# A change to a kernel

A Trainium2 kernel in Tile. Each change is traced through the code before it is run; then its result is given, and at the end why.

## The inputs

From the reference program:

~~~python
D_MODEL = 1024
BATCH = 1
SEQ = 1024
DEPTH = 1
GRID_W = 64
CTX_LEN = 256
LRU_WIDTH = 1280
LRU_BLOCKS = 16
LRU_BLOCK = LRU_WIDTH // LRU_BLOCKS
LRU_CONV = 4
LRU_C = 8.0
RWKV_HEAD = 64
RWKV_WIDTH = 1024
RWKV_HEADS = RWKV_WIDTH // RWKV_HEAD
LORA_W = 64
LORA_A = 64
LORA_G = 160
RWKV_IN = 3 * RWKV_WIDTH + 2 * LORA_W + 2 * LORA_A + LORA_G
N_IN = 2 * LRU_WIDTH + RWKV_IN + 2 * D_MODEL
D_FF = ((8 * D_MODEL // 3 + 255) // 256) * 256
RMS_EPS = 1e-6
GN_EPS = 64e-5
L2_EPS = 1e-12
kernel_name = 'hybrid_rglru_rwkv7_prefix_block'
~~~

## The kernel

This version passes the check below. Parts that the changes do not touch are left out, as marked.

~~~python
import math
from contextlib import ExitStack
import concourse.bass as bass
import concourse.tile as tile
from concourse import mybir
from concourse._compat import with_exitstack
F32 = mybir.dt.float32
F32R = mybir.dt.float32r
AF = mybir.ActivationFunctionType
ALU = mybir.AluOpType
AX = mybir.AxisListType
PSUM = bass.MemoryType.PSUM
DRAM = bass.MemoryType.DRAM
P = 128
D = 1024
KD = D // P
SEQ = 1024
CTX = 256
T = SEQ + CTX
GRID_W = 64
ROWS = SEQ // GRID_W
LRU = 1280
LBLK = 16
LB = 80
NH = 16
NU = 2 * NH
NSTEP = T // 32
DFF = 2816
KF = DFF // P
LORA_G2 = 32
C0 = math.exp(-0.5)
NEGC0 = -C0
RMS_EPS = 1e-6
GN_EPS = 64e-5
L2_EPS = 1e-12
SEGS = ((0, 512), (512, 512), (1024, 256))
UX0, UY0, R0, K0, V0, WD0, AD0, GD0, GL0, GR0 = 0, 10, 20, 28, 36, 44, 45, 46, 47, 55
NOSYNC = mybir.DependencyInfo(mybir.DependencyClass.NoSync, mybir.DependencyReason.DATA)
class Ctx:
    act_last = None
    def act(self, *a, **b):
        ins = self.nc.scalar.activation(*a, **b).ins
        if self.act_last is not None:
            self.tc.add_manual_dep(ins, self.act_last, NOSYNC, reason="table order")
        self.act_last = ins.name
def bcast(ap, axis, n):
    a = ap.unsqueeze(axis)
    shape = list(a.shape)
    shape[axis] = n
    return a.to_broadcast(shape)
def split(nc, hi, lo, src, eng=None):
    if eng is None:
        nc.scalar.copy(hi, src)
    else:
        eng.tensor_copy(hi, src)
    nc.vector.tensor_tensor(lo, src, hi.bitcast(F32), ALU.subtract)
def load_split(k, src, n, tag):
    nc = k.nc
    raw = k.wpool.tile([P, n], F32, name="wraw_" + tag, tag="wraw", bufs=k.wbufs[0])
    nc.sync.dma_start(raw, src)
    hi = k.wpool.tile([P, n], F32R, name="whi_" + tag, tag="whi", bufs=k.wbufs[1])
    lo = k.wpool.tile([P, n], F32R, name="wlo_" + tag, tag="wlo", bufs=k.wbufs[1])
    split(nc, hi, lo, raw)
    return hi, lo
def mm3(nc, out, wh, wl, xh, xl, first, last):
    nc.tensor.matmul(out, wh, xh, start=first, stop=False)
    nc.tensor.matmul(out, wh, xl, start=False, stop=False)
    nc.tensor.matmul(out, wl, xh, start=False, stop=last)
def rstd_all(k, pool, psum, src, n, tag, bufs=2):
    nc = k.nc
    sq = pool.tile([P, KD, n], F32, name="sq_" + tag, tag="sq", bufs=bufs)
    nc.scalar.activation(sq, src, AF.Square)
    ss = psum.tile([P, 512], F32, name="ss_" + tag, tag="ss", bufs=2)
    for kk in range(KD):
        nc.tensor.matmul(ss[:, 0:n], k.ones, sq[:, kk], start=(kk == 0), stop=(kk == KD - 1))
    rt = pool.tile([P, n], F32, name="rt_" + tag, tag="rt", bufs=2)
    nc.scalar.activation(rt, ss[:, 0:n], AF.Sqrt, bias=k.eps_rms, scale=1.0 / D)
    rs = pool.tile([P, n], F32, name="rs_" + tag, tag="rstd", bufs=5)
    nc.vector.reciprocal(rs, rt)
    return rs
def modulated(k, pool, src, rs, n, gs, sh, hi, lo, tag):
    nc = k.nc
    for kk in range(KD):
        t = pool.tile([P, n], F32, name=f"mt_{tag}_{kk}", tag="mt", bufs=4)
        nc.vector.scalar_tensor_tensor(t, src[:, kk], gs[:, kk:kk + 1], rs, ALU.mult, ALU.mult)
        nc.scalar.activation(hi[:, kk], t, AF.Identity, bias=sh[:, kk:kk + 1])
        nc.vector.scalar_tensor_tensor(lo[:, kk], t, sh[:, kk:kk + 1], hi[:, kk].bitcast(F32), ALU.add, ALU.subtract)
def adaln_pe(k, pool, psum, t, cs):
    nc = k.nc
    wm = pool.tile([P, 2, D], F32, name=f"wm{t}", tag="wm", bufs=2)
    nc.sync.dma_start(wm, k.A["w_mod"][t:t + 2].rearrange("t p f -> p t f"))
    ps = psum.tile([P, 2, 2], F32, name=f"psmod{t}", tag="psmod", bufs=2)
    for i in range(2):
        for kk in range(KD):
            nc.tensor.matmul(ps[:, i], wm[:, i, kk * P:(kk + 1) * P], k.csil[:, kk], start=(kk == 0), stop=(kk == KD - 1))
    nc.vector.tensor_tensor(k.modv[:, t:t + 2], ps, bcast(k.bmod[:, t:t + 2], 2, 2), ALU.add)
def adaln_dve(k, pool, csb, t, cs, n=2):
    nc = k.nc
    wm = pool.tile([P, n, D], F32, name=f"wmt{t}", tag="wmt", bufs=2 if n > 1 else 1)
    nc.sync.dma_start(wm, k.A["w_modT"][t - 8:t - 8 + n].rearrange("t p f -> p t f"))
    for i in range(n):
        for c in cs:
            scr = wm[:, i]
            if c < len(cs) - 1:
                scr = pool.tile([P, D], F32, name=f"scr{t}_{i}_{c}", tag="scr", bufs=1)
            nc.vector.scalar_tensor_tensor(scr, wm[:, i], 1.0, csb[:, c], ALU.mult, ALU.mult, accum_out=k.modv[:, t + i, c:c + 1])
    for c in cs:
        nc.vector.tensor_tensor(k.modv[:, t:t + n, c], k.modv[:, t:t + n, c], k.bmod[:, t:t + n], ALU.add)
def silu_rows(k, pool, n):
    csb = pool.tile([P, n, D], F32, name="csb")
    k.nc.sync.dma_start(csb, bcast(k.A["c_rows"][0:n], 0, P))
    k.nc.scalar.activation(csb, csb, AF.Silu)
    return csb
def small(k, name, shape, pool=None):
    t = (pool or k.cpool).tile(shape, F32, name="c_" + name)
    k.nc.sync.dma_start(t, k.A[name])
    return t
def phase0(k):
    nc, A = k.nc, k.A
# ... lines 120 to 122 left out
    k.ident = small(k, "ident", [P, P])
    k.gffn = small(k, "norm_ffn_g", [P, KD])
    k.gfin = small(k, "norm_final_g", [P, KD])
    k.ones = k.cpool.tile([P, P], F32, name="ones")
    nc.gpsimd.memset(k.ones, 1.0)
    k.eps_rms = k.cpool.tile([P, 1], F32, name="eps_rms")
    nc.gpsimd.memset(k.eps_rms, RMS_EPS)
    k.csil = k.cpool.tile([P, KD, 2], F32, name="csil")
    nc.scalar.activation(k.csil, cc, AF.Silu)
    k.modv = k.cpool.tile([P, 48, 2], F32, name="modv")
def phase0_h(k):
    nc, A = k.nc, k.A
    with k.tc.tile_pool(name="p0", bufs=1) as pool, k.tc.tile_pool(name="ps0", bufs=1, space=PSUM) as ps:
        csb = silu_rows(k, pool, 2)
        xs, rs = [], []
        for s in range(5):
            xt = pool.tile([P, KD, 256], F32, name=f"xt{s}")
# ... lines 140 to 146 left out
        gs = k.cpool.tile([P, 2, KD], F32, name="gs_mix")
        sh = k.cpool.tile([P, 2, KD], F32, name="sh_mix")
# ... lines 149 to 154 left out
def inproj(k, m, ps, has_ctx, mt=P, src=None):
    nc = k.nc
    src = k.A["w_in"][m] if src is None else src
    outs = [(ps.tile([P, 512], F32, name=f"pin{m}_{c}", tag="in", bufs=k.inbufs)[0:mt, 0:w], c, w) for c, w in SEGS[0:3 if has_ctx else 2]]
    for f in range(2):
        n = KD // 2 * mt
        raw = k.wpool.tile([P, n], F32, name=f"wraw{m}_{f}", tag="wraw", bufs=2)
        nc.sync.dma_start(raw, src[:, f * n:(f + 1) * n])
        hi = k.wpool.tile([P, n], F32R, name=f"whi{m}_{f}", tag="whi", bufs=2)
        lo = k.wpool.tile([P, n], F32R, name=f"wlo{m}_{f}", tag="wlo", bufs=2)
# ... lines 165 to 171 left out
def phase_ux(k):
    nc = k.nc
    k.inbufs = 3
    with k.tc.tile_pool(name="pux", bufs=1) as pool, k.tc.tile_pool(name="psux", bufs=2, space=PSUM) as ps, \
            k.tc.tile_pool(name="pl1", bufs=1) as k.lpool1, k.tc.tile_pool(name="plru", bufs=4) as lp:
# ... lines 177 to 180 left out
        for m in range(10):
            outs = inproj(k, UX0 + m, ps, True)
            u = pool.tile([P, T], F32, name=f"ux{m}", tag="ux")
# ... lines 184 to 191 left out
        fill = plain(k, pool, ps)
# ... lines 193 to 202 left out
        for _ in bg:
            pass
NFILL = 12
def plain(k, pool, ps, start=0):
    jobs = [(UY0 + i, k.uy_d, i) for i in range(10)]
    jobs += [(GL0 + i, k.gl_d, i) for i in range(8)] + [(GR0 + i, k.gr_d, i) for i in range(8)]
    for m, dst, i in jobs[start:]:
        for o, c, w in inproj(k, m, ps, False):
            u = pool.tile([P, 512], F32, name=f"ev{m}_{c}", tag="ev", bufs=1)
            k.nc.scalar.copy(u, o)
            k.nc.sync.dma_start(dst[i * P:(i + 1) * P, c:c + w], u)
        yield
def prio_next(k, g, off):
    with k.tc.high_priority(offset=off):
        next(g, None)
def lru_consts(k):
# ... lines 219 to 225 left out
    w = [k.lpool1.tile(n, F32, name=f"lt{i}") for i in range(5)]
# ... lines 227 to 239 left out
    k.cpos = k.lpool1.tile(n, F32, name="cpos")
    nc.vector.scalar_tensor_tensor(k.cpos, p, 2.0, ab, ALU.mult, ALU.add)
    nc.vector.tensor_scalar(k.cpos, k.cpos, 8.0, None, ALU.mult)
    k.cneg = k.lpool1.tile(n, F32, name="cneg")
    nc.vector.tensor_scalar(k.cneg, k.cpos, -1.0, None, ALU.mult)
UPAD = 3 + CTX + 3 + SEQ + 3
UQ = CTX + 3 + SEQ
LGB = (3, 4, 4, 6)
def lru_blocks(k, pool, ps):
    nc = k.nc
    ups = [k.lpool1.tile([LB, UPAD], F32, name=f"upad{i}") for i in range(2)]
# ... lines 251 to 254 left out
    def load(n):
        up = ups[n % 2]
        rows = slice(n * LB, (n + 1) * LB)
        nc.sync.dma_start(up[:, 3:3 + CTX], k.ux_d[rows, SEQ:T])
        nc.sync.dma_start(up[:, 6 + CTX:6 + CTX + SEQ], k.ux_d[rows, 0:SEQ])
        gw = pool.tile([LB, 2, 2, LB], F32, name=f"gw{n}", tag="gw", bufs=2)
        nc.sync.dma_start(gw, k.A["lru_w"][n])
        return up, gw
    def conv(n):
        up, gw = load(n)
        out = []
        for d in range(2):
            xc = pool.tile([LB, UQ], F32, name=f"lxc{n}_{d}", tag="lxc", bufs=LGB[3])
            tap = lambda j: up[:, j:j + UQ] if d == 0 else up[:, 6 - j:6 - j + UQ]
            nc.scalar.activation(xc, tap(3), AF.Identity, bias=k.lcb[:, n, d:d + 1], scale=k.lcw[:, n, d, 3:4])
            for j in range(3):
                nc.vector.scalar_tensor_tensor(xc, tap(j), k.lcw[:, n, d, j:j + 1], xc, ALU.mult, ALU.add)
            out.append([xc, gw])
        return out
# ... lines 274 to 278 left out
    for n in range(LBLK + 1):
# ... lines 280 to 283 left out
        if n < LBLK:
            gw = cur[0][1]
            sc = lambda v, d: v[:, n, d:d + 1]
            st = lambda nm, d, b: pool.tile([LB, UQ], F32, name=f"{nm}{n}_{d}", tag=nm, bufs=b)
            cur = [[cur[d][0], st("lg0", d, LGB[0]), st("lg1", d, LGB[1]), st("la", d, LGB[2])] for d in range(2)]
            for d in range(2):
                for g in range(2):
                    t = cur[d][1 + g]
                    for o, w in ((0, 1024), (1024, UQ - 1024)):
                        pg = ps.tile([LB, 1024], F32, name=f"pg{n}_{d}_{g}_{o}", tag="pg", bufs=2)
# ... lines 294 to 329 left out
def shift(k, pool, outs, m, mt, tag, bufs=1):
    nc = k.nc
    n = T if len(outs) == 3 else SEQ
    z = pool.tile([mt, n], F32, name=f"z{m}", tag=tag, bufs=bufs)
# ... lines 334 to 343 left out
def mu_consts(k):
    nc = k.nc
    k.mu = small(k, "mu", [P, 27, 2], k.hpool)
    k.mu2 = small(k, "mu2", [LORA_G2, 2], k.hpool)
    for n, mu, sh in (("cmu", k.mu, [P, 27]), ("cmu2", k.mu2, [LORA_G2, 1])):
        c = k.hpool.tile(sh, F32, name=n)
        flat = mu if len(mu.shape) == 3 else bcast(mu, 1, 1)
        nc.vector.tensor_reduce(c, flat, AX.X, ALU.add)
        nc.vector.tensor_scalar(c, c, -1.0, 1.0, ALU.mult, ALU.add)
        setattr(k, n, c)
def a2_consts(k):
    nc = k.nc
    k.blk2 = small(k, "blk2", [P, 2], k.c2pool)
    k.rkblk = small(k, "rkblk", [P, KD, 2], k.c2pool)
    k.kk_k = small(k, "rwkv_k_k", [P, KD], k.c2pool)
    k.ka = small(k, "rwkv_k_a", [P, KD], k.c2pool)
    k.ka1 = k.c2pool.tile([P, KD], F32, name="ka1")
    nc.vector.tensor_scalar(k.ka1, k.ka, -1.0, 1.0, ALU.mult, ALU.add)
    k.w0 = small(k, "rwkv_w0", [P, 2, KD], k.c2pool)
    k.a0 = small(k, "rwkv_a0", [P, 2, KD], k.c2pool)
def kk_norm(k, pool, ps, zk, j):
    nc = k.nc
    ss = ps.tile([P, 10, 2], F32, name=f"kss{j}", tag="aux")
    for o, n in SEGS:
        sq = pool.tile([P, 512], F32, name=f"ksq{j}_{o}", tag="ksq", bufs=2)
# ... lines 369 to 371 left out
    rt = pool.tile([P, 10, 2], F32, name=f"krt{j}", tag="krt", bufs=1)
    nc.scalar.activation(rt, ss, AF.Sqrt)
    nc.vector.tensor_scalar(rt, rt, L2_EPS, None, ALU.max)
    rr = pool.tile([P, 10, 2], F32, name=f"krr{j}", tag="krr", bufs=1)
    nc.vector.reciprocal(rr, rt)
    kk = pool.tile([P, T], F32, name=f"kk{j}", tag="kk", bufs=2)
    for o, n in SEGS:
        rx = pool.tile([P, 4, 2, 64], F32, name=f"krx{j}_{o}", tag="ksq", bufs=2)
        nc.scalar.copy(rx[:, 0:n // P], bcast(rr[:, o // P:o // P + n // P], 3, 64))
        pb = ps.tile([P, 512], F32, name=f"kpb{j}_{o}", tag="aux")
# ... lines 382 to 385 left out
def v_rows(k, pool, ps, zv, j):
    nc = k.nc
    for o, n in SEGS:
        nt = n // P
        vt = pool.tile([P, 4, P], F32, name=f"vt{j}_{o}", tag="vt")
        pv = ps.tile([P, 4, P], F32, name=f"pv{j}_{o}", tag="aux", bufs=1)
        for t in range(nt):
            nc.tensor.transpose(pv[:, t], zv[:, o + t * P:o + (t + 1) * P], k.ident)
        nc.scalar.copy(vt[:, 0:nt], pv[:, 0:nt])
        nc.sync.dma_start(k.v_d.rearrange("(t p) c -> p t c", p=P)[:, o // P:o // P + nt, j * P:(j + 1) * P], vt[:, 0:nt])
def step_of(d, c):
    lat = SEQ // 32
    c = c + 8 if c < lat else c - lat
    return c if d == 0 else (7 - c if c < 8 else 47 - c)
def steps(ap, d, c, n, by=1):
    a = step_of(d, c)
    return ap[a::(by if d == 0 else -by)][0:n]
WSEGS = ((1024, 0), (256, 512), (768,))
def wkv_operands(k, pool, ps, zr, zk, kk, j):
# ... lines 405 to 407 left out
    k.bc = pool.tile([P, 32, 16, 2], F32, name=f"bc{j}", tag="bc", bufs=1)
    def gates(o):
        sl = slice(o, o + n)
        Gs, as_ = [], []
        for d in range(2):
            G = k.gpad[d][k.gturn % 2]
            lo_, hi_ = (0, 64) if d == 0 else (1, 65)
            rs = slice(d * 64, d * 64 + 64)
            pz = ps.tile([P, 2, n], F32, name=f"pz{j}_{o}_{d}", tag="pz", bufs=1)
# ... lines 417 to 419 left out
            a = pool.tile([P, n], F32, name=f"av{j}_{o}_{d}", tag="av", bufs=4)
# ... lines 421 to 430 left out
    def operands(o, Gs, as_):
        lat = o < SEQ
        s0 = o // 64
        sl = slice(o, o + n)
        tl = lambda nm, d, b=4: pool.tile([P, n], F32, name=f"{nm}{j}_{o}_{d}", tag=nm, bufs=b)
        kds, kms = [], []
        for d in range(2):
# ... lines 438 to 441 left out
            em = pool.tile([P, 4, 65], F32, name=f"em{j}_{o}_{d}", tag="em", bufs=4)
# ... lines 443 to 448 left out
            kb = pool.tile([P, 4, 2, 2, 32], F32, name=f"kb{j}_{o}_{d}", tag="kb", bufs=3)
            kr = pool.tile([P, 4, 2, 2, 32], F32, name=f"kr{j}_{o}_{d}", tag="kr", bufs=3)
# ... lines 451 to 465 left out
            km = pool.tile([P, 4, 2, P], F32, name=f"km{j}_{o}_{d}", tag="km", bufs=2)
            pt = ps.tile([P, 4, P], F32, name=f"pkt{j}_{o}_{d}", tag="aux")
# ... lines 468 to 471 left out
        fl = lambda t, h, e, c: t[64 * h:64 * h + 64, e, c].rearrange("p x s -> p (x s)")
        pm = ps.tile([P, 2, 2, 4, 64], F32, name=f"pm{j}_{o}", tag="pm", bufs=1)
# ... lines 474 to 487 left out
        if lat:
            nc.gpsimd.tensor_tensor(kds[0], kds[0], kds[1], ALU.add)
            nc.gpsimd.tensor_tensor(kds[0], kds[0], zr[:, sl], ALU.mult)
            pbn = ps.tile([P, 2, 2], F32, name=f"pbn{j}_{o}", tag="aux")
# ... lines 492 to 499 left out
def wkv_inverse(k, pool, bc, j, ctx):
    nc = k.nc
    nm = f"{j}_{int(ctx)}"
    X = pool.tile([P, 32, 32], F32, name="X" + nm, tag="X", bufs=1)
    nc.gpsimd.memset(X, 0.0)
    nc.gpsimd.memset(X.rearrange("p a b -> p (a b)")[:, ::33], 1.0)
    bpt = pool.tile([P, 32, 32], F32, name="bp" + nm, tag="bp", bufs=1)
# ... lines 507 to 509 left out
    for t in range(31):
        m = 31 - t
        tmp = pool.tile([P, 256], F32, name=f"it{nm}_{t}", tag="itmp", bufs=1)
# ... lines 513 to 517 left out
    xo = pool.tile([P, 32, 32], F32, name="xo" + nm, tag="bp", bufs=1)
# ... lines 519 to 523 left out
        src = xo[32 * g:32 * g + 32]
# ... lines 525 to 532 left out
def phase_a2(k):
    nc = k.nc
    k.inbufs = 3
    with k.tc.tile_pool(name="pa2c", bufs=1) as cp, k.tc.tile_pool(name="pa2", bufs=2) as pool, \
            k.tc.tile_pool(name="psa2", bufs=2, space=PSUM) as ps:
        k.c2pool = cp
        a2_consts(k)
        k.pdec = cp.tile([P, 2, 20, KD], F32, name="pdec")
        k.reset = cp.tile([P, 261], F32, name="reset")
# ... lines 542 to 544 left out
        for d in range(2):
            g = [cp.tile([P, 4, 65], F32, name=f"gpad{d}_{i}") for i in range(2)]
# ... lines 547 to 549 left out
        k.msk = cp.tile([P, 2, 64], F32, name="msk")
        nc.sync.dma_start(k.msk, k.A["wkv_mask"])
        for n in ("w2", "a2"):
            t = cp.tile([P, D], F32, name="l" + n)
            nc.sync.dma_start(t, k.A["rwkv_" + n])
            setattr(k, n, t)
        k.bcc = cp.tile([P, 32, 4, 4, 2], F32, name="bcc")
# ... lines 557 to 560 left out
        for m, mt, src, dst in ((GD0, P, None, k.gd_d[0:P]), (28 + R0 - 1, LORA_G2, k.A["w_gd2"], k.gd_d[P:P + LORA_G2])):
# ... lines 562 to 564 left out
        fl = lambda b: b.rearrange("p t a b -> p t (a b)")
        invs = []
        def turn(n):
            for _ in range(n):
                while invs and next(invs[0], 0) == 0:
                    invs.pop(0)
        def prepare(j):
            zk = shift(k, pool, inproj(k, K0 + j, ps, True), K0 + j - R0, P, "zk", 2)
            zr = shift(k, pool, inproj(k, R0 + j, ps, False), j, P, "zr", 2)
            return zr, zk, kk_norm(k, pool, ps, zk, j)
        fill = plain(k, pool, ps, NFILL)
        nf, nd = 26 - NFILL, 0
# ... lines 577 to 593 left out
def interleave(main, nmain, bg, nbg):
    done = 0
    for i, _ in enumerate(main):
        while done < nbg * (i + 1) // nmain:
            prio_next(k, bg, 400)
            done += 1
    for _ in bg:
        pass
NRING = 3
ORDER = ([8, 9] + list(range(8)), [9, 8] + list(range(7, -1, -1)))
def wkv_setup(k):
    nc, bp = k.nc, k.bp
    z = lambda n, sh: bp.tile(sh, F32, name=n)
    k.skx = [z(f"skx{i}", [P, NU, P]) for i in range(NRING)]
    for i, t in enumerate(k.skx):
        (nc.vector.tensor_copy if i % 2 else nc.scalar.copy)(t[0:64, :, 0:64], bcast(k.ident[0:64, 0:64], 1, NU))
    k.xbd = [z(f"xbd{i}", [P, 8, 4, 32]) for i in range(2)]
    for t in k.xbd:
        nc.gpsimd.memset(t, 0.0)
    k.pb = z("pb", [64, 2, 2, 20, KD])
    nc.sync.dma_start(k.pb.rearrange("p h d e j -> p h (d e j)"), k.pd_d.rearrange("(h p) f -> p h f", p=64))
    k.xc = {}
    k.tvu = None
def chunk(s, d):
    return ORDER[d][s // 4], (s % 4 if d == 0 else 3 - s % 4)
def pair(ap, i0, i1):
    return ap[i0:i1 + 1:i1 - i0] if i1 > i0 else ap[i0::i1 - i0][0:2]
def chunk_id(s, d):
    b, c = chunk(s, d)
    return 4 * b + c
def new_tvu(k, s):
    nc = k.nc
    ts = []
    src = pair(k.v_d.rearrange("(c s) f -> c s f", s=32), chunk_id(s, 0), chunk_id(s, 1))
    for a in range(2):
        t = k.bpool.tile([P, 2, 8, 64], F32, name=f"tvu{s}_{a}", tag=f"tvu{a}", bufs=2)
        nc.sync.dma_start(t[64:96].rearrange("p d h i -> p d (h i)"), src[:, :, a * 512:a * 512 + 512].rearrange("d s f -> s d f"))
        ts.append(t)
    return ts
def wkv_load(k, s):
    nc = k.nc
    sk = k.skx[s % NRING]
    if s % 4 == 0:
        xc = k.bpool.tile([P, 4, 2, 4, 32], F32, name=f"xc{s}", tag="xc", bufs=2)
        nc.sync.dma_start(xc.rearrange("p n a v t -> p (n a v t)"), k.x_d[:, s:s + 4].rearrange("p s f -> p (s f)"))
        k.xc[s // 4] = xc
    nc.sync.dma_start(sk[0:64, :, 64:P], k.kr_d[s])
    nc.sync.dma_start(sk[64:P].rearrange("p u f -> p (u f)"), k.kbm_d[s].rearrange("r u f -> r (u f)"))
def wkv_chain(k, s):
    nc, pool, ps = k.nc, k.bpool, k.psb
    lat = s >= 8
    if k.tvu is None:
        k.tvu = new_tvu(k, s)
        for t in k.tvu:
            nc.vector.memset(t[0:64], 0.0)
    tvu = k.tvu
    sk = k.skx[s % NRING]
    nxt = new_tvu(k, s + 1) if s + 1 < NSTEP else None
    xb = k.xbd[s % 2]
    for g in range(4):
        gr = slice(32 * g, 32 * g + 32)
        nc.gpsimd.tensor_copy(xb[gr, :, g], k.xc[s // 4][gr, s % 4].rearrange("p a v t -> p (a v) t"))
    unit = lambda a, d, i: d * NH + a * 8 + i
    ru, rs = [], []
    for a in range(2):
        t = ps.tile([P, 2, 4, 64], F32, name=f"ru{s}_{a}", tag="ru", bufs=2)
        for g in range(4):
            for v in range(4):
                i = (g % 2) * 4 + v
                nc.tensor.matmul(t[32 * g:32 * g + 32, 0, v], sk[0:96, unit(a, g // 2, i), 96:P], tvu[a][0:96, g // 2, i], start=True, stop=True)
        r = pool.tile([P, 4, 64], F32, name=f"rs{s}_{a}", tag="rs", bufs=2)
        nc.scalar.copy(r, t[:, 0])
        ru.append(t)
        rs.append(r)
    yield
    for a in range(2):
        for v in range(4):
            nc.tensor.matmul(ru[a][:, 1, v], xb[:, a * 4 + v].rearrange("p a b -> p (a b)"), rs[a][:, v], start=True, stop=True)
        for g in range(4):
            gr = slice(32 * g, 32 * g + 32)
            h0 = (g % 2) * 4
            (nc.scalar.copy if g % 2 else nc.vector.tensor_copy)(tvu[a][96:P, g // 2, h0:h0 + 4], ru[a][gr, 1])
    yield
    m = slice(0, 96 if lat else 64)
    ys = pool.tile([96, 2, D], F32, name=f"ys{s}", tag="ys", bufs=2) if lat else None
    for a in range(2):
        for d in range(2):
            b, c = chunk(s, d)
            py = ps.tile([P, 8, 64], F32, name=f"py{s}_{a}_{d}", tag="py", bufs=3)
            for i in range(8):
                nc.tensor.matmul(py[m, i], sk[:, unit(a, d, i), m], tvu[a][:, d, i], start=True, stop=True)
            if nxt is not None:
                nt = nxt[a][0:64, d]
                if s % 2 == 0:
                    nc.scalar.copy(nt, py[0:64])
                else:
                    b1, c1 = chunk(s + 1, d)
                    pv = k.pb[:, :, d, b1 * 2 + c1 // 2, a * 4:a * 4 + 4].rearrange("p h j -> p j h")
                    nc.vector.tensor_tensor(nt.rearrange("p (j h) i -> p j h i", h=2), py[0:64].rearrange("p (j h) i -> p j h i", h=2), bcast(pv, 3, 64), ALU.mult)
            if lat:
                nc.scalar.copy(ys[64:96, d, a * 512:a * 512 + 512], py[64:96].rearrange("p v i -> p (v i)"))
        yield
    if lat:
        yd = pair(k.y_d.rearrange("d (c s) f -> (d c) s f", s=32), chunk_id(s, 0), 32 + chunk_id(s, 1))
        nc.sync.dma_start(yd.rearrange("d s f -> s d f"), ys[64:96])
    k.tvu = nxt
def lru_out(k, pool, ps):
    nc, A = k.nc, k.A
    for q in range(2):
        sl = slice(q * 512, q * 512 + 512)
        hs = []
        for i in range(10):
            r = slice(i * P, (i + 1) * P)
            h = pool.tile([P, 512], F32, name=f"lh{q}_{i}", tag="lh", bufs=2)
            u = pool.tile([P, 512], F32, name=f"lu{q}_{i}", tag="lu", bufs=2)
            nc.sync.dma_start(h, k.lru_d[r, sl])
            nc.sync.dma_start(u, k.uy_d[r, sl])
            k.act(u, u, AF.Gelu_apprx_tanh)
            nc.vector.tensor_tensor(h, h, u, ALU.mult)
            hi = pool.tile([P, 512], F32R, name=f"lhi{q}_{i}", tag="lhi", bufs=10)
            lo = pool.tile([P, 512], F32R, name=f"llo{q}_{i}", tag="llo", bufs=10)
            split(nc, hi, lo, h)
            hs.append((hi, lo))
        yield
        for o in range(KD):
            raw = pool.tile([P, 10 * P], F32, name=f"olr{q}_{o}", tag="olr", bufs=1)
            nc.sync.dma_start(raw, A["w_o_lru"][o])
            whi = pool.tile([P, 10 * P], F32R, name=f"olh{q}_{o}", tag="olh", bufs=2)
            wlo = pool.tile([P, 10 * P], F32R, name=f"oll{q}_{o}", tag="oll", bufs=2)
            split(nc, whi, wlo, raw)
            g = pool.tile([P, 512], F32, name=f"olg{q}_{o}", tag="olg", bufs=2)
            nc.sync.dma_start(g, k.gl_d[o * P:(o + 1) * P, sl])
            nc.scalar.activation(g, g, AF.Sigmoid)
            p = ps.tile([P, 512], F32, name=f"pol{q}_{o}", tag="fl", bufs=3)
            for i in range(10):
                c = slice(i * P, (i + 1) * P)
                mm3(nc, p, whi[:, c], wlo[:, c], hs[i][0], hs[i][1], i == 0, i == 9)
            t = pool.tile([P, 512], F32, name=f"olt{q}_{o}", tag="olt", bufs=2)
            nc.vector.tensor_tensor(t, p, g, ALU.mult)
            nc.sync.dma_start(k.t1_d[o * P:(o + 1) * P, sl], t)
            yield
def phase_b(k):
    with k.tc.tile_pool(name="olp", bufs=1) as op, k.tc.tile_pool(name="pso", bufs=1, space=PSUM) as pso, \
            k.tc.tile_pool(name="bp", bufs=1) as k.bp, k.tc.tile_pool(name="bpool", bufs=1) as k.bpool, \
            k.tc.tile_pool(name="psb", bufs=1, space=PSUM) as k.psb:
        fill = lru_out(k, op, pso)
        for _ in range(10):
            next(fill)
        wkv_setup(k)
        for s in range(NRING):
            wkv_load(k, s)
        for s in range(NSTEP):
            if s % 5 == 3:
                next(fill, None)
            for _ in wkv_chain(k, s):
                pass
            if s + NRING < NSTEP:
                wkv_load(k, s + NRING)
        for _ in fill:
            pass
def group_norm(k, pool, ps, tb):
    nc = k.nc
    tok = slice(tb * P, (tb + 1) * P)
    big = lambda nm: pool.tile([P, NH, 64], F32, name=f"{nm}{tb}", tag=nm)
    sm = lambda nm: pool.tile([P, NH], F32, name=f"{nm}{tb}", tag=nm)
    flat = lambda t: t.rearrange("p a i -> p (a i)")
    y, y1, v = big("gy"), big("gy1"), big("gv")
    for t, src in ((y, k.y_d[0, tok]), (y1, k.y_d[1, tok]), (v, k.v_d[tok])):
        nc.sync.dma_start(flat(t), src)
    nc.vector.tensor_tensor(y, y, y1, ALU.add)
    s, s2, rt, rs = sm("gs"), sm("gs2"), sm("grt"), sm("grs")
    nc.vector.tensor_reduce(s, y, AX.X, ALU.add)
    nc.vector.tensor_scalar(s, s, 1.0 / 64, None, ALU.mult)
    nc.vector.tensor_tensor(y, y, bcast(s, 2, 64), ALU.subtract)
    nc.scalar.activation(y1, y, AF.Square)
    nc.vector.tensor_reduce(s2, y1, AX.X, ALU.add)
    nc.scalar.activation(rt, s2, AF.Sqrt, bias=k.eps_gn, scale=1.0 / 64)
    nc.vector.reciprocal(rs, rt)
    nc.vector.tensor_tensor(y, y, bcast(rs, 2, 64), ALU.mult)
    nc.vector.tensor_tensor(flat(y), flat(y), k.lng, ALU.mult)
    nc.vector.tensor_tensor(flat(y), flat(y), k.lnb, ALU.add)
    nc.vector.tensor_tensor(v, v, bcast(k.bonus[:, tb].rearrange("p j h -> p (j h)"), 2, 64), ALU.mult)
    nc.vector.tensor_tensor(y, y, v, ALU.add)
    pg = ps.tile([P, D], F32, name=f"pgate{tb}", tag="pgate", bufs=1)
    for q in range(2):
        c = slice(q * 512, q * 512 + 512)
        nc.tensor.matmul(pg[:, c], k.gd1[:, tok], k.g21[:, c], start=True, stop=False)
        nc.tensor.matmul(pg[:, c], k.gd2[:, tok], k.g22[:, c], start=False, stop=True)
    nc.vector.tensor_tensor(flat(y), flat(y), pg, ALU.mult)
    pt = ps.tile([P, KD, P], F32, name=f"prw{tb}", tag="prw", bufs=1)
    for j in range(KD):
        nc.tensor.transpose(pt[:, j], flat(y)[:, j * P:(j + 1) * P], k.ident)
    nc.scalar.copy(k.rwT[:, :, tok], pt)
def proj(k, ps, name, w, nk, xs):
    nc = k.nc
    p = ps.tile([P, 512], F32, name=name, tag="mm")
    for kk in range(nk):
        c = slice(kk * P, (kk + 1) * P)
        mm3(nc, p, w[0][:, c], w[1][:, c], xs[0](kk), xs[1](kk), kk == 0, kk == nk - 1)
    return p
def phase_c1(k):
    nc, A, tc = k.nc, k.A, k.tc
    with tc.tile_pool(name="pc1", bufs=1) as cp, tc.tile_pool(name="psc1", bufs=3, space=PSUM) as ps:
        t1 = cp.tile([P, KD, SEQ], F32, name="t1")
        k.rwT = k.x1
        with tc.tile_pool(name="pc1a", bufs=2) as gp:
            for n, src, sh in (("gd1", k.gd_d[0:P], [P, SEQ]), ("gd2", k.gd_d[P:P + LORA_G2], [LORA_G2, SEQ]),
                               ("g21", A["rwkv_g2"][0:P], [P, D]), ("g22", A["rwkv_g2"][P:P + LORA_G2], [LORA_G2, D]),
                               ("lng", A["rwkv_ln_g"], [P, D]), ("lnb", A["rwkv_ln_b"], [P, D])):
                t = gp.tile(sh, F32, name="n_" + n, bufs=1)
                nc.sync.dma_start(t, src)
                setattr(k, n, t)
            for tb in range(8):
                group_norm(k, gp, ps, tb)
            nc.sync.dma_start(t1, k.t1_d.rearrange("(o p) t -> p o t", p=P))
        with tc.tile_pool(name="pc1b", bufs=1) as bp, tc.tile_pool(name="pc1g", bufs=2) as lp:
            rhi = bp.tile([P, KD, SEQ], F32R, name="rhi")
            rlo = bp.tile([P, KD, SEQ], F32R, name="rlo")
            csb = silu_rows(k, bp, 1)
            for tb in range(8):
                s = slice(tb * P, tb * P + P)
                split(nc, rhi[:, :, s], rlo[:, :, s], k.rwT[:, :, s])
            nc.sync.dma_start(k.x1, A["xT"])
            for o in range(KD):
                w = load_split(k, A["w_o_rwkv"][o], D, f"or{o}")
                g = lp.tile([P, SEQ], F32, name=f"gr{o}", tag="g")
                nc.sync.dma_start(g, k.gr_d[o * P:(o + 1) * P])
                nc.scalar.activation(g, g, AF.Sigmoid)
                for q in range(2):
                    sl = slice(q * 512, q * 512 + 512)
                    p = proj(k, ps, f"por{q}_{o}", w, KD, (lambda i: rhi[:, i, sl], lambda i: rlo[:, i, sl]))
                    nc.vector.tensor_tensor(g[:, sl], p, g[:, sl], ALU.mult)
                nc.vector.tensor_tensor(t1[:, o], t1[:, o], g, ALU.add)
                for i in range(2):
                    adaln_dve(k, lp, csb, 16 + 4 * o + 2 * i, (0,))
        with tc.tile_pool(name="pc1m", bufs=1) as bp:
            mhi = bp.tile([P, KD, SEQ], F32R, name="mhi")
            mlo = bp.tile([P, KD, SEQ], F32R, name="mlo")
            for o in range(KD):
                split(nc, mhi[:, o], mlo[:, o], t1[:, o])
            for o in range(KD):
                w = load_split(k, A["w_out"][o], D, f"wo{o}")
                for q in range(2):
                    sl = slice(q * 512, q * 512 + 512)
                    p = proj(k, ps, f"pwo{q}_{o}", w, KD, (lambda i: mhi[:, i, sl], lambda i: mlo[:, i, sl]))
                    nc.vector.scalar_tensor_tensor(k.x1[:, o, sl], p, k.modv[:, 16 + o, 0:1], k.x1[:, o, sl], ALU.mult, ALU.add)
FGROUPS = ((0, 6), (6, 6), (12, 5), (17, 5))
def phase_c2(k):
    nc, A, tc = k.nc, k.A, k.tc
    with tc.tile_pool(name="pc2", bufs=1) as cp:
        hhi = cp.tile([P, KD, SEQ], F32R, name="fhi")
        hlo = cp.tile([P, KD, SEQ], F32R, name="flo")
        gs = cp.tile([P, KD], F32, name="gs_ffn")
        nc.vector.tensor_scalar(gs, k.modv[:, 32:40, 0], 1.0, None, ALU.add)
        nc.vector.tensor_tensor(gs, gs, k.gffn, ALU.mult)
        sh = cp.tile([P, KD], F32, name="sh_ffn")
        nc.vector.tensor_copy(sh, k.modv[:, 24:32, 0])
        with tc.tile_pool(name="pc2n", bufs=2) as pool, tc.tile_pool(name="psc2n", bufs=2, space=PSUM) as ps:
            for s in range(4):
                sl = slice(s * 256, s * 256 + 256)
                rs = rstd_all(k, pool, ps, k.x1[:, :, sl], 256, f"f{s}")
                modulated(k, pool, k.x1[:, :, sl], rs, 256, gs, sh, hhi[:, :, sl], hlo[:, :, sl], f"f{s}")
        with tc.tile_pool(name="pc2f", bufs=2) as pool, tc.tile_pool(name="psc2", bufs=2, space=PSUM) as ps:
            for f0, nf in FGROUPS:
                ahi = pool.tile([P, 6, SEQ], F32R, name=f"ahi{f0}", tag="ahi", bufs=1)
                alo = pool.tile([P, 6, SEQ], F32R, name=f"alo{f0}", tag="alo", bufs=1)
                for i in range(nf):
                    f = f0 + i
                    wg = load_split(k, A["w_ffn_in"][f], D, f"fg{f}")
                    wu = load_split(k, A["w_ffn_in"][KF + f], D, f"fu{f}")
                    for q in range(2):
                        sl = slice(q * 512, q * 512 + 512)
                        xs = (lambda j: hhi[:, j, sl], lambda j: hlo[:, j, sl])
                        pg = proj(k, ps, f"pfg{f}_{q}", wg, KD, xs)
                        pu = proj(k, ps, f"pfu{f}_{q}", wu, KD, xs)
                        a = pool.tile([P, 512], F32, name=f"sil{f}_{q}", tag="sil")
                        nc.scalar.activation(a, pg, AF.Silu)
                        nc.vector.tensor_tensor(a, a, pu, ALU.mult)
                        split(nc, ahi[:, i, sl], alo[:, i, sl], a)
                for o in range(KD):
                    w = load_split(k, A["w_ffn_out"][o][:, f0 * P:(f0 + nf) * P], nf * P, f"fo{f0}_{o}")
                    for q in range(2):
                        sl = slice(q * 512, q * 512 + 512)
                        p = proj(k, ps, f"pfo{f0}_{o}_{q}", w, nf, (lambda j: ahi[:, j, sl], lambda j: alo[:, j, sl]))
                        nc.vector.scalar_tensor_tensor(k.x1[:, o, sl], p, k.modv[:, 40 + o, 0:1], k.x1[:, o, sl], ALU.mult, ALU.add)
def phase_out(k):
    nc, tc = k.nc, k.tc
    with tc.tile_pool(name="pout", bufs=2) as pool, tc.tile_pool(name="psout", bufs=2, space=PSUM) as ps:
        for s in range(4):
            sl = slice(s * 256, s * 256 + 256)
            rs = rstd_all(k, pool, ps, k.x1[:, :, sl], 256, f"o{s}")
            xn = pool.tile([P, KD, 256], F32, name=f"xo{s}", tag="xn")
            for kk in range(KD):
                nc.vector.scalar_tensor_tensor(xn[:, kk], k.x1[:, kk, sl], k.gfin[:, kk:kk + 1], rs, ALU.mult, ALU.mult)
            nc.sync.dma_start(k.out.rearrange("(k p) t -> p k t", p=P)[:, :, sl], xn)
def scratch(k):
    d = k.dpool
    t = lambda n, s: d.tile(s, F32, name=n)
    k.ux_d = t("ux_d", [LRU, T])
    k.lru_d = t("lru_d", [LRU, SEQ])
    k.uy_d = t("uy_d", [LRU, SEQ])
    k.gl_d = t("gl_d", [D, SEQ])
    k.gr_d = t("gr_d", [D, SEQ])
    k.gd_d = t("gd_d", [P + LORA_G2, SEQ])
    k.v_d = t("v_d", [T, D])
    k.kr_d = t("kr_d", [NSTEP, 64, NU, 64])
    k.kbm_d = t("kbm_d", [NSTEP, 64, NU, P])
    k.x_d = t("x_d", [P, NSTEP, 256])
    k.pd_d = t("pd_d", [P, 2 * 20 * KD])
    k.t1_d = t("t1_d", [D, SEQ])
    k.y_d = t("y_d", [2, SEQ, D])
@with_exitstack
def tile_hybrid_block(ctx: ExitStack, tc: tile.TileContext, A, out, stop=None, dump=None):
    k = Ctx()
    k.tc, k.nc, k.A, k.out = tc, tc.nc, A, out
    pool = lambda *a, **b: ctx.enter_context(tc.tile_pool(*a, **b))
    k.cpool = pool(name="cpool", bufs=1)
    k.dpool = pool(name="dpool", bufs=1, space=DRAM)
    scratch(k)
    def end(name, **arrs):
        if dump is not None and stop == name:
            for n, a in ((n, arrs[n]) for n in dump):
                k.nc.sync.dma_start(dump[n], a)
        return stop == name
    phase0(k)
    with ExitStack() as ha:
        k.hpool = hp = ha.enter_context(tc.tile_pool(name="hpool", bufs=1))
        k.hhi = hp.tile([P, KD, T], F32R, name="hhi")
        k.hlo = hp.tile([P, KD, T], F32R, name="hlo")
        k.wpool = ha.enter_context(tc.tile_pool(name="wpool", bufs=2))
# ... lines 924 to 929 left out
        k.bonus = k.cpool.tile([P, 8, 8, 2], F32, name="bonus")
# ... lines 931 to 934 left out
    if end("b", y=k.y_d, lruh=k.lru_d, uy=k.uy_d, gl=k.gl_d, gr=k.gr_d):
        return
    k.wpool = pool(name="wpoolc", bufs=2)
    k.wbufs = (2, 2)
    xp = pool(name="xpool", bufs=1)
    k.x1 = xp.tile([P, KD, SEQ], F32, name="x1")
    k.eps_gn = k.cpool.tile([P, 1], F32, name="eps_gn")
    k.nc.vector.memset(k.eps_gn, GN_EPS)
    phase_c1(k)
    if end("c1", x1=k.x1):
        return
    phase_c2(k)
    phase_out(k)
def unlayout(r):
    import numpy as np
    return np.ascontiguousarray(np.asarray(r).T.reshape(GRID_W, ROWS, D).transpose(1, 0, 2).reshape(1, SEQ, D))
# ... lines 951 to 955 left out
    def ktiles(a):
        return ca(a.reshape(-1, P, a.shape[1]).transpose(1, 0, 2))
    def wtiles(w):
        kin, n = w.shape
        return ca(w.reshape(kin // P, P, n // P, P).transpose(2, 1, 0, 3).reshape(n // P, P, kin))
    def cols(v):
        return ca(v.reshape(-1, P).T)
    o = {}
    x = g["x"][0].reshape(ROWS, GRID_W, D).transpose(1, 0, 2).reshape(SEQ, D)
    o["xT"] = ktiles(x.T)
# ... lines 966 to 985 left out
    wg = w[:, z + 3456:6048]
# ... lines 987 to 1010 left out
    o["w_o_rwkv"] = wtiles(g["w_o_rwkv"])
# ... lines 1012 to 1015 left out
_INS = ['x', 'c', 'ctx', 'c_ctx', 'norm_mix_g', 'norm_ffn_g', 'w_mod', 'b_mod', 'w_in', 'lru_conv_w', 'lru_conv_b',
# ... lines 1017 to 1019 left out
def kernel(**inputs):
# ... lines 1021 to 1027 left out
    for name, a in layout({n: inputs[n] for n in _INS}).items():
        a = _np.ascontiguousarray(a)
        arrays[f"in_{name}_dram"] = a
        args[name] = nc.dram_tensor(f"in_{name}_dram", a.shape, _mybir.dt.from_np(a.dtype), kind="ExternalInput").ap()
    out = nc.dram_tensor("out_0_dram", (D, SEQ), F32, kind="ExternalOutput").ap()
# ... lines 1033 to 1037 left out
~~~

## The check

Each version is built for the chip and then run in the instruction-level simulator with its race detector on. The run must end, and the outputs must be finite and agree with the reference within bounds. A version can fail by a data race, a semaphore race, a deadlock, NaN or inf, wrong values, a read of memory that it has not written, or a refusal by the build. The simulator fills memory that was never written with NaN and refuses most reads of bytes that still belong to an earlier tile. Tile gives a tile its slot at its first write; tiles of one tag take their slots in the order in which the code first writes them, while other ready work may be reordered; a deadlock over slots is found when the kernel is built.

## Change 1, to the kernel above

~~~diff
--- before.py
+++ after.py
@@ -127,6 +127,9 @@
     nc.gpsimd.memset(k.ones, 1.0)
     k.eps_rms = k.cpool.tile([P, 1], F32, name="eps_rms")
     nc.gpsimd.memset(k.eps_rms, RMS_EPS)
+    k.eps_gn = k.cpool.tile([P, 1], F32, name="eps_gn")
+    nc.gpsimd.memset(k.eps_gn, GN_EPS)
+    k.gbufs = 1
     k.csil = k.cpool.tile([P, KD, 2], F32, name="csil")
     nc.scalar.activation(k.csil, cc, AF.Silu)
     k.modv = k.cpool.tile([P, 48, 2], F32, name="modv")
@@ -600,6 +603,7 @@
     for _ in bg:
         pass
 NRING = 3
+PB = 3000
 ORDER = ([8, 9] + list(range(8)), [9, 8] + list(range(7, -1, -1)))
 def wkv_setup(k):
     nc, bp = k.nc, k.bp
@@ -732,30 +736,77 @@
             nc.vector.tensor_tensor(t, p, g, ALU.mult)
             nc.sync.dma_start(k.t1_d[o * P:(o + 1) * P, sl], t)
             yield
+HALVES = ((2, 3, 4, 5), (0, 1, 6, 7))
+HSEGS = (((256, 0, 512),), ((0, 0, 256), (768, 256, 256)))
+def half_load(k, half, dst, src):
+    for t, c, w in HSEGS[half]:
+        k.nc.sync.dma_start(dst[..., c:c + w], src[..., t:t + w])
 def phase_b(k):
-    with k.tc.tile_pool(name="olp", bufs=1) as op, k.tc.tile_pool(name="pso", bufs=1, space=PSUM) as pso, \
-            k.tc.tile_pool(name="bp", bufs=1) as k.bp, k.tc.tile_pool(name="bpool", bufs=1) as k.bpool, \
-            k.tc.tile_pool(name="psb", bufs=1, space=PSUM) as k.psb:
-        fill = lru_out(k, op, pso)
-        for _ in range(10):
-            next(fill)
-        wkv_setup(k)
-        for s in range(NRING):
-            wkv_load(k, s)
-        for s in range(NSTEP):
-            if s % 5 == 3:
-                next(fill, None)
-            for _ in wkv_chain(k, s):
+    nc, tc = k.nc, k.tc
+    with tc.tile_pool(name="bp", bufs=1, side="right") as k.bp, tc.tile_pool(name="bpool", bufs=1, side="right") as k.bpool, \
+            tc.tile_pool(name="pso", bufs=1, space=PSUM) as pso, tc.tile_pool(name="psb", bufs=1, space=PSUM) as k.psb:
+        steps = iter(range(NSTEP))
+        def run(n):
+            for _ in range(n):
+                s = next(steps)
+                with tc.high_priority(offset=PB):
+                    for _ in wkv_chain(k, s):
+                        pass
+                    if s + NRING < NSTEP:
+                        wkv_load(k, s + NRING)
+        with tc.tile_pool(name="olp", bufs=1) as op:
+            fill = lru_out(k, op, pso)
+            for _ in range(10):
+                next(fill)
+            wkv_setup(k)
+            for s in range(NRING):
+                wkv_load(k, s)
+            csb = silu_rows(k, op, 1)
+            for i in range(26):
+                if i % 2 == 1:
+                    next(fill, None)
+                adaln_dve(k, op, csb, 16 + i, (0,), 1)
+                if i == 25:
+                    for t in range(42, 48):
+                        adaln_dve(k, op, csb, t, (0,), 1)
+                run(1)
+            for _ in fill:
                 pass
-            if s + NRING < NSTEP:
-                wkv_load(k, s + NRING)
-        for _ in fill:
-            pass
-def group_norm(k, pool, ps, tb):
+        run(2)
+        with tc.tile_pool(name="gnb", bufs=1) as gp, tc.tile_pool(name="gnr", bufs=1) as rp:
+            gn_consts(k, gp, 0)
+            rhl = [rp.tile([P, KD, 512], F32R, name=f"r{x}0") for x in ("hi", "lo")]
+            k.wpool, k.wbufs = gp, (1, 2)
+            for i, tb in enumerate((3, 4, 2, 5)):
+                if tb == 2:
+                    run(4)
+                group_norm(k, gp, pso, tb, 0, rhl)
+            run(4)
+            def keep(o, g):
+                nc.sync.dma_start(k.t1_d[o * P:(o + 1) * P, 256:768], g)
+            for o in range(KD):
+                rwkv_out(k, gp, pso, 0, o, rhl, keep)
+                if o % 4 == 3:
+                    run(1)
+            for _ in steps:
+                pass
+def gn_consts(k, pool, half):
+    A = k.A
+    for n, src, sh in (("gd1", k.gd_d[0:P], [P, 512]), ("gd2", k.gd_d[P:P + LORA_G2], [LORA_G2, 512])):
+        t = pool.tile(sh, F32, name=f"n_{n}{half}", tag=n, bufs=1)
+        half_load(k, half, t, src)
+        setattr(k, n, t)
+    for n, src, sh in (("g21", A["rwkv_g2"][0:P], [P, D]), ("g22", A["rwkv_g2"][P:P + LORA_G2], [LORA_G2, D]),
+                       ("lng", A["rwkv_ln_g"], [P, D]), ("lnb", A["rwkv_ln_b"], [P, D])):
+        t = pool.tile(sh, F32, name=f"n_{n}{half}", tag=n, bufs=1)
+        k.nc.sync.dma_start(t, src)
+        setattr(k, n, t)
+def group_norm(k, pool, ps, tb, half, rhl):
     nc = k.nc
     tok = slice(tb * P, (tb + 1) * P)
-    big = lambda nm: pool.tile([P, NH, 64], F32, name=f"{nm}{tb}", tag=nm)
-    sm = lambda nm: pool.tile([P, NH], F32, name=f"{nm}{tb}", tag=nm)
+    col = slice(HALVES[half].index(tb) * P, (HALVES[half].index(tb) + 1) * P)
+    big = lambda nm: pool.tile([P, NH, 64], F32, name=f"{nm}{tb}", tag=nm, bufs=k.gbufs)
+    sm = lambda nm: pool.tile([P, NH], F32, name=f"{nm}{tb}", tag=nm, bufs=2)
     flat = lambda t: t.rearrange("p a i -> p (a i)")
     y, y1, v = big("gy"), big("gy1"), big("gv")
     for t, src in ((y, k.y_d[0, tok]), (y1, k.y_d[1, tok]), (v, k.v_d[tok])):
@@ -771,72 +822,64 @@
     nc.vector.reciprocal(rs, rt)
     nc.vector.tensor_tensor(y, y, bcast(rs, 2, 64), ALU.mult)
     nc.vector.tensor_tensor(flat(y), flat(y), k.lng, ALU.mult)
-    nc.vector.tensor_tensor(flat(y), flat(y), k.lnb, ALU.add)
-    nc.vector.tensor_tensor(v, v, bcast(k.bonus[:, tb].rearrange("p j h -> p (j h)"), 2, 64), ALU.mult)
+    nc.gpsimd.tensor_tensor(v, v, bcast(k.bonus[:, tb].rearrange("p j h -> p (j h)"), 2, 64), ALU.mult)
+    nc.gpsimd.tensor_tensor(flat(v), flat(v), k.lnb, ALU.add)
     nc.vector.tensor_tensor(y, y, v, ALU.add)
-    pg = ps.tile([P, D], F32, name=f"pgate{tb}", tag="pgate", bufs=1)
     for q in range(2):
         c = slice(q * 512, q * 512 + 512)
-        nc.tensor.matmul(pg[:, c], k.gd1[:, tok], k.g21[:, c], start=True, stop=False)
-        nc.tensor.matmul(pg[:, c], k.gd2[:, tok], k.g22[:, c], start=False, stop=True)
-    nc.vector.tensor_tensor(flat(y), flat(y), pg, ALU.mult)
-    pt = ps.tile([P, KD, P], F32, name=f"prw{tb}", tag="prw", bufs=1)
-    for j in range(KD):
-        nc.tensor.transpose(pt[:, j], flat(y)[:, j * P:(j + 1) * P], k.ident)
-    nc.scalar.copy(k.rwT[:, :, tok], pt)
-def proj(k, ps, name, w, nk, xs):
-    nc = k.nc
-    p = ps.tile([P, 512], F32, name=name, tag="mm")
+        pg = ps.tile([P, 512], F32, name=f"pgate{tb}_{q}", tag="fl", bufs=3)
+        nc.tensor.matmul(pg, k.gd1[:, col], k.g21[:, c], start=True, stop=False)
+        nc.tensor.matmul(pg, k.gd2[:, col], k.g22[:, c], start=False, stop=True)
+        nc.vector.tensor_tensor(flat(y)[:, c], flat(y)[:, c], pg, ALU.mult)
+    for q in range(2):
+        pt = ps.tile([P, 4, P], F32, name=f"prw{tb}_{q}", tag="fl", bufs=3)
+        for j in range(4):
+            nc.tensor.transpose(pt[:, j], flat(y)[:, (4 * q + j) * P:(4 * q + j + 1) * P], k.ident)
+        split(nc, rhl[0][:, 4 * q:4 * q + 4, col], rhl[1][:, 4 * q:4 * q + 4, col], pt)
+def rwkv_out(k, pool, ps, half, o, rhl, sink):
+    nc = k.nc
+    w = load_split(k, k.A["w_o_rwkv"][o], D, f"or{half}_{o}")
+    rows = slice(o * P, (o + 1) * P)
+    g = pool.tile([P, 512], F32, name=f"gr{half}_{o}", tag="gg", bufs=2)
+    t = pool.tile([P, 512], F32, name=f"gt{half}_{o}", tag="gt", bufs=2)
+    half_load(k, half, g, k.gr_d[rows])
+    half_load(k, half, t, k.t1_d[rows])
+    nc.scalar.activation(g, g, AF.Sigmoid)
+    p = proj(k, ps, f"por{half}_{o}", w, KD, (lambda i: rhl[0][:, i], lambda i: rhl[1][:, i]))
+    nc.vector.tensor_tensor(g, p, g, ALU.mult)
+    nc.gpsimd.tensor_tensor(g, g, t, ALU.add)
+    sink(o, g)
+def proj(k, ps, name, w, nk, xs, tag="fl", bufs=3):
+    nc = k.nc
+    p = ps.tile([P, 512], F32, name=name, tag=tag, bufs=bufs)
     for kk in range(nk):
         c = slice(kk * P, (kk + 1) * P)
         mm3(nc, p, w[0][:, c], w[1][:, c], xs[0](kk), xs[1](kk), kk == 0, kk == nk - 1)
     return p
+def mix_out(k, ps, half, mhl):
+    for o in range(KD):
+        w = load_split(k, k.A["w_out"][o], D, f"wo{half}_{o}")
+        p = proj(k, ps, f"pwo{half}_{o}", w, KD, (lambda i: mhl[0][:, i], lambda i: mhl[1][:, i]))
+        x = k.x1[:, o, half * 512:half * 512 + 512]
+        k.nc.vector.scalar_tensor_tensor(x, p, k.modv[:, 16 + o, 0:1], x, ALU.mult, ALU.add)
 def phase_c1(k):
     nc, A, tc = k.nc, k.A, k.tc
-    with tc.tile_pool(name="pc1", bufs=1) as cp, tc.tile_pool(name="psc1", bufs=3, space=PSUM) as ps:
-        t1 = cp.tile([P, KD, SEQ], F32, name="t1")
-        k.rwT = k.x1
-        with tc.tile_pool(name="pc1a", bufs=2) as gp:
-            for n, src, sh in (("gd1", k.gd_d[0:P], [P, SEQ]), ("gd2", k.gd_d[P:P + LORA_G2], [LORA_G2, SEQ]),
-                               ("g21", A["rwkv_g2"][0:P], [P, D]), ("g22", A["rwkv_g2"][P:P + LORA_G2], [LORA_G2, D]),
-                               ("lng", A["rwkv_ln_g"], [P, D]), ("lnb", A["rwkv_ln_b"], [P, D])):
-                t = gp.tile(sh, F32, name="n_" + n, bufs=1)
-                nc.sync.dma_start(t, src)
-                setattr(k, n, t)
-            for tb in range(8):
-                group_norm(k, gp, ps, tb)
-            nc.sync.dma_start(t1, k.t1_d.rearrange("(o p) t -> p o t", p=P))
-        with tc.tile_pool(name="pc1b", bufs=1) as bp, tc.tile_pool(name="pc1g", bufs=2) as lp:
-            rhi = bp.tile([P, KD, SEQ], F32R, name="rhi")
-            rlo = bp.tile([P, KD, SEQ], F32R, name="rlo")
-            csb = silu_rows(k, bp, 1)
-            for tb in range(8):
-                s = slice(tb * P, tb * P + P)
-                split(nc, rhi[:, :, s], rlo[:, :, s], k.rwT[:, :, s])
-            nc.sync.dma_start(k.x1, A["xT"])
-            for o in range(KD):
-                w = load_split(k, A["w_o_rwkv"][o], D, f"or{o}")
-                g = lp.tile([P, SEQ], F32, name=f"gr{o}", tag="g")
-                nc.sync.dma_start(g, k.gr_d[o * P:(o + 1) * P])
-                nc.scalar.activation(g, g, AF.Sigmoid)
-                for q in range(2):
-                    sl = slice(q * 512, q * 512 + 512)
-                    p = proj(k, ps, f"por{q}_{o}", w, KD, (lambda i: rhi[:, i, sl], lambda i: rlo[:, i, sl]))
-                    nc.vector.tensor_tensor(g[:, sl], p, g[:, sl], ALU.mult)
-                nc.vector.tensor_tensor(t1[:, o], t1[:, o], g, ALU.add)
-                for i in range(2):
-                    adaln_dve(k, lp, csb, 16 + 4 * o + 2 * i, (0,))
-        with tc.tile_pool(name="pc1m", bufs=1) as bp:
-            mhi = bp.tile([P, KD, SEQ], F32R, name="mhi")
-            mlo = bp.tile([P, KD, SEQ], F32R, name="mlo")
-            for o in range(KD):
-                split(nc, mhi[:, o], mlo[:, o], t1[:, o])
-            for o in range(KD):
-                w = load_split(k, A["w_out"][o], D, f"wo{o}")
-                for q in range(2):
-                    sl = slice(q * 512, q * 512 + 512)
-                    p = proj(k, ps, f"pwo{q}_{o}", w, KD, (lambda i: mhi[:, i, sl], lambda i: mlo[:, i, sl]))
-                    nc.vector.scalar_tensor_tensor(k.x1[:, o, sl], p, k.modv[:, 16 + o, 0:1], k.x1[:, o, sl], ALU.mult, ALU.add)
+    with tc.tile_pool(name="pc1", bufs=1) as cp, tc.tile_pool(name="psc1", bufs=1, space=PSUM) as ps:
+        for half in range(2):
+            half_load(k, half, k.x1[:, :, half * 512:half * 512 + 512], A["xT"])
+        hl = lambda nm: [cp.tile([P, KD, 512], F32R, name=nm + x) for x in ("hi", "lo")]
+        mid, rhl, out = hl("m0"), hl("r1"), hl("m1")
+        for o in range(KD):
+            t = cp.tile([P, 512], F32, name=f"mt{o}", tag="gt", bufs=2)
+            half_load(k, 0, t, k.t1_d[o * P:(o + 1) * P])
+            split(nc, mid[0][:, o], mid[1][:, o], t)
+        gn_consts(k, cp, 1)
+        for tb in (1, 6, 0, 7):
+            group_norm(k, cp, ps, tb, 1, rhl)
+        mix_out(k, ps, 0, mid)
+        for o in range(KD):
+            rwkv_out(k, cp, ps, 1, o, rhl, lambda o, g: split(nc, out[0][:, o], out[1][:, o], g))
+        mix_out(k, ps, 1, out)
 FGROUPS = ((0, 6), (6, 6), (12, 5), (17, 5))
 def phase_c2(k):
     nc, A, tc = k.nc, k.A, k.tc
@@ -864,8 +907,8 @@
                     for q in range(2):
                         sl = slice(q * 512, q * 512 + 512)
                         xs = (lambda j: hhi[:, j, sl], lambda j: hlo[:, j, sl])
-                        pg = proj(k, ps, f"pfg{f}_{q}", wg, KD, xs)
-                        pu = proj(k, ps, f"pfu{f}_{q}", wu, KD, xs)
+                        pg = proj(k, ps, f"pfg{f}_{q}", wg, KD, xs, "fl", 6)
+                        pu = proj(k, ps, f"pfu{f}_{q}", wu, KD, xs, "fl", 6)
                         a = pool.tile([P, 512], F32, name=f"sil{f}_{q}", tag="sil")
                         nc.scalar.activation(a, pg, AF.Silu)
                         nc.vector.tensor_tensor(a, a, pu, ALU.mult)
@@ -874,7 +917,7 @@
                     w = load_split(k, A["w_ffn_out"][o][:, f0 * P:(f0 + nf) * P], nf * P, f"fo{f0}_{o}")
                     for q in range(2):
                         sl = slice(q * 512, q * 512 + 512)
-                        p = proj(k, ps, f"pfo{f0}_{o}_{q}", w, nf, (lambda j: ahi[:, j, sl], lambda j: alo[:, j, sl]))
+                        p = proj(k, ps, f"pfo{f0}_{o}_{q}", w, nf, (lambda j: ahi[:, j, sl], lambda j: alo[:, j, sl]), "fl", 6)
                         nc.vector.scalar_tensor_tensor(k.x1[:, o, sl], p, k.modv[:, 40 + o, 0:1], k.x1[:, o, sl], ALU.mult, ALU.add)
 def phase_out(k):
     nc, tc = k.nc, k.tc
@@ -885,7 +928,8 @@
             xn = pool.tile([P, KD, 256], F32, name=f"xo{s}", tag="xn")
             for kk in range(KD):
                 nc.vector.scalar_tensor_tensor(xn[:, kk], k.x1[:, kk, sl], k.gfin[:, kk:kk + 1], rs, ALU.mult, ALU.mult)
-            nc.sync.dma_start(k.out.rearrange("(k p) t -> p k t", p=P)[:, :, sl], xn)
+            t0 = (256, 512, 0, 768)[s]
+            nc.sync.dma_start(k.out.rearrange("(k p) t -> p k t", p=P)[:, :, t0:t0 + 256], xn)
 def scratch(k):
     d = k.dpool
     t = lambda n, s: d.tile(s, F32, name=n)
@@ -938,8 +982,6 @@
     k.wbufs = (2, 2)
     xp = pool(name="xpool", bufs=1)
     k.x1 = xp.tile([P, KD, SEQ], F32, name="x1")
-    k.eps_gn = k.cpool.tile([P, 1], F32, name="eps_gn")
-    k.nc.vector.memset(k.eps_gn, GN_EPS)
     phase_c1(k)
     if end("c1", x1=k.x1):
         return
~~~

### Trace

1. Hunks in order.
 - phase0: `k.eps_gn` moves to a GpSimd memset in cpool; `k.gbufs = 1`.
 - `PB = 3000`: a priority offset.
 - phase_b: right-side pools bp/bpool, PSUM pools pso/psb, an iterator `steps`, `run(n)`, adaln tiles 16 to 47, and half 0 of group norm and the rwkv projection inside pools gnb/gnr.
 - `gn_consts`, `half_load`, `group_norm`, `rwkv_out`, `proj` (tag "fl"), `mix_out`: work by halves of 512 tokens.
 - phase_c1: the second half, tiles m0, r1, m1, and x1 columns in half order.
 - phase_c2: tag "fl" with 6 buffers.
 - phase_out: output columns `t0 = (256, 512, 0, 768)[s]`.
 - The late eps_gn memset is removed.

2. eps_gn. Does its write still precede the read? `nc.gpsimd.memset(k.eps_gn, GN_EPS)` sits in phase0 and group_norm reads it in phase_b. The tile is a tracked [P,1] in SBUF. Closed.

3. PSUM in phase_b. ru is [P,2,4,64] = 512 fp32, one bank, bufs 2. py is one bank, bufs 3. "fl" is one bank, bufs 3. The sum is 8, which equals the 8 banks the Trainium skill's PSUM page gives. In c1 only 3 are used. In c2 there are 6, after psc2n closes. These fit.

4. SBUF in phase_b.
 - bp: 3 × 16 + 2 × 4 + 2.5 = 58.5 KiB.
 - bpool: xc 8, tvu 16, rs 2, ys 16 = 42. Together 100.5.
 - olp: lh/lu 8, lhi/llo 40, olr 5, olh/oll 20, olg 4, olt 4, csb 4, wmt 4 = 89. Running total 189.5 KiB plus a small cpool.
 - gnb: consts 20, weights 4+8+8, big tiles 12, gg/gt 8, so about 60; gnr 32. Running total 192.5 plus cpool.
 - c1: x1 32, wpoolc 24, hl tiles 96, consts 20, big 12, gg/gt 8 = 192.
 The printed cpool tiles are a few KiB: ident and ones 0.5 each, bonus 0.5, modv 0.375. The limit is about 208 KiB. Some cpool lines are left out, so that total is not exact, but no overflow is visible.

5. adaln coverage. i = 0 gives t = 16, i = 25 gives t = 41, then 42 to 47 run. That is 32 tiles with n = 1, reading `w_modT[t - 8:t - 8 + n]`. With `cs=(0,)`, `scr` is `wm[:, i]`, so no scr tile is needed. modv 16 to 47, column 0, is complete before c1 reads `k.modv[:, 16 + o, 0:1]`. Closed.

6. lru_out fill. It yields 2 × (1 + 8) = 18 times. 10 go up front, the odd i give up to 13 more, and `next(fill, None)` tolerates the end. t1_d is therefore fully written before rwkv_out reads it.

7. Operands of the new instructions. The GpSimd ops in group_norm take v, k.bonus and k.lnb, all SBUF. In rwkv_out, `nc.gpsimd.tensor_tensor(g, g, t, ALU.add)` is SBUF too. `split(..., pt)` has ScalarE read PSUM, then VectorE subtracts with one PSUM input and one SBUF input, within the one-PSUM-input rule. The gate multiply has one PSUM input. Legal. The reordering y·lng + (v·bonus + lnb) is the same sum.

8. Column maps. HSEGS[0] is tokens 256 to 767; HSEGS[1] puts 0 to 255 at 0 and 768 to 1023 at 256. In half 1, tb = 6 has index 2 and column 256, which is token 768. x1 half 0 goes out at 256 and 512, half 1 at 0 and 768, matching t0. `keep` writes t1_d columns 256:768 and the `mt` tiles reload the same ones. The maps agree.

9. Are y_d blocks ready when group_norm reads them? For direction 0, block tb is at ORDER index 2 + tb, steps 4(2+tb) to 4(2+tb)+3. For direction 1 it is at index 9 − tb.
 - tb = 3: d0 steps 20–23, d1 24–27. tb = 4 is the mirror. The loop ran 26 steps and `run(2)` makes 28, covering 0–27. Ready.
 - tb = 2: d0 16–19, d1 28–31. `run(4)` makes 32. Ready. tb = 5 is the mirror.

10. Do the remaining steps run? NSTEP = 1280/32 = 40. After `run(4)` the count is 36. In `for o in range(KD)`, `if o % 4 == 3` holds at o = 3 and o = 7, so steps 36 and 37 run and the count is 38. Then comes:
 `for _ in steps:` / `pass`
 Here `steps` is `iter(range(NSTEP))`, plain integers. `wkv_chain` is called only inside `run`. Iterating yields 38 and 39 and discards them. Steps 38 and 39 are never issued.
 Question: could another caller issue them? phase_c1 makes no call to wkv_chain or run, and `run` is local to phase_b. None does.

11. Which bytes go unwritten? chunk(38, 0) is ORDER[0][9] = 7 with c = 2, y_d[0] rows 7·128+64 = 960 to 991. chunk(39, 0) gives 992 to 1023. chunk(38, 1) is ORDER[1][9] = 0 with c = 3 − 2 = 1, y_d[1] rows 32 to 63. chunk(39, 1) gives rows 0 to 31. The only writer is `nc.sync.dma_start(yd.rearrange(...), ys[64:96])` at the end of wkv_chain. y_d is a DRAM scratch tile with no initial fill.

12. Are those rows read? phase_c1 runs `for tb in (1, 6, 0, 7): group_norm(...)`. tb = 1 needs d1 index 8, steps 32–35, done. tb = 6 needs d0 32–35, done. tb = 0 loads `k.y_d[1, tok]`, rows 0 to 127, of which 0 to 63 were never written. tb = 7 loads `k.y_d[0, tok]`, rows 896 to 1023, of which 960 to 1023 were never written. The bytes hold the NaN fill. Their loads feed `nc.vector.tensor_tensor(y, y, y1, ALU.add)`, the norm, the transpose and the projection into x1 and the output.

13. Could something fail earlier? wkv_load at s = 36 and 37 is skipped by `s + NRING < NSTEP`; the loads for 38 and 39 were issued at 35 and 36 and are only unused. new_tvu(38) is loaded at step 37 and its state written, then dropped. No later step reads it. "fl" slots are taken in code order. half 0's reads of t1_d precede `keep`'s writes row by row and Tile tracks that dependency. No cycle is visible.

14. Weighing. The discarded steps 38 and 39 are certain on every schedule: 128 rows of y_d in total are read in phase_c1 with no writer. The first event is the load of never-written scratch for tb = 0. Space and the hidden cpool lines are only minor doubts. The forecast is failure by a read of memory never written, with NaN as the alternative name for the same fault.

Verdict before the run: it reads memory that it has not written, or goes out of bounds (chance of passing: 3 in 100).

### Result

The version produced NaN or inf.

~~~text
NonfiniteError: y_d_72 has 65536 nan elements, 50%
~~~

## Trying a fix

Steps 10 to 12 found it: y_d rows of steps 38 and 39 stay unwritten. For tb = 0, 64 of 128 rows of 1024 are missing, the message's 65536 elements and 50% (tb = 7 gives the same count). The repair must run both steps; `run(2)` does.

~~~diff
--- before.py
+++ after.py
@@ -789,6 +789,5 @@
                 if o % 4 == 3:
                     run(1)
-            for _ in steps:
-                pass
+            run(2)
 def gn_consts(k, pool, half):
     A = k.A
~~~

The step calls now sum to 26 + 2 + 4 + 4 + 2 + 2 = 40, so every block of y_d has a writer before phase_c1 loads it, and the iterator is not overrun. No new tile tag or pool appears, so space totals stand. Some risk remains from slot order across the last two steps and from phase_c1 onward, whose values the NaN may have hidden. Column maps and operand rules look sound, so a pass is likely. Chance of passing: 90 in 100.

The patched version passed the check.

The run confirms that issuing steps 38 and 39 removes the NaN and that nothing later in phase_c1 fails behind it; the patched version was not run on a chip. `run(2)` cures the fault and keeps the change whole. It gives up nothing that the change set out to do: the last two steps are traced after all eight `rwkv_out` calls of half 0, where the change had its drain. Raising the count of an earlier `run` call would also bring the sum to 40 (not run).

## Why change 1 failed

The rule is the check's own: memory never written holds NaN. An iterator from `range` holds integers and does no work itself, so exhausting it issues nothing. Before the change, `for s in range(NSTEP)` in `phase_b` held the call of `wkv_chain` in its own body, so no step could be dropped. A chip would be harmed too, because the code never computes these rows and the norm would use whatever the scratch held (not run).

The trace in hindsight. The forecast of a failure and its cause were right, though the verdict named a read of unwritten memory first and the check reported NaN or inf. Steps 10 to 12 decided it, and step 14 names NaN as the same fault's other face, which is how the message words it.

Step 13 is false in "wkv_load at s = 36 and 37 is skipped": 36 + 3 = 39 is below 40, so s = 36 loads step 39 and only s = 37 skips. Its next clause, loads "issued at 35 and 36", is the right count.

The result settles that the build took the program, so the space doubt of step 4, which rested partly on left-out cpool lines, did not bite. The patched version passed with all 40 steps issued.

To carry over. When a loop over work is replaced by an iterator of step numbers drawn through a helper, add up every helper call against the total, and check that a final drain, where there is one, calls the helper for any step still left rather than only consuming the numbers.
